# A change to a kernel

A Trainium2 kernel in Tile. Each change is traced through the code before it is run; then its result is given, and at the end why.

## The inputs

From the reference program:

~~~python
D_MODEL = 1024
BATCH = 1
SEQ = 256
DEPTH = 1
CHUNK = 64
Q_BLOCK = 128
EPS = 1e-6
FOX_HEADS = 4
FOX_DIM = 128
GDN_HEADS = 4
GDN_DK = 128
GDN_DV = 128
GDN_CONV = 4
SB_HEADS = 4
SB_DIM = 128
MEM_TOKENS = 256
MEM_HEADS = 4
MEM_DIM = 128
D_FF = 2816
FFN_CONV = 3
N_BRANCH = 3
FOX_W = FOX_HEADS * FOX_DIM
GDN_KW = GDN_HEADS * GDN_DK
GDN_VW = GDN_HEADS * GDN_DV
SB_W = SB_HEADS * SB_DIM
MEM_W = MEM_HEADS * MEM_DIM
IN_SPLITS = (
    FOX_W, FOX_W, FOX_W, FOX_HEADS,
    GDN_KW, GDN_KW, GDN_VW, GDN_HEADS, GDN_HEADS, GDN_VW,
    SB_W, SB_W, SB_W,
    N_BRANCH * D_MODEL,
)
N_IN = sum(IN_SPLITS)
RET_WIDTH = D_MODEL // 2
RET_HEADS = 4
RET_HEAD_DIM = RET_WIDTH // RET_HEADS
CONV_WIDTH = D_MODEL - RET_WIDTH
CONV_GROUPS = 8
CONV_K = 3
MIX_WIDTH = RET_WIDTH + CONV_WIDTH
IN_COLS = 4 * RET_WIDTH + 3 * CONV_WIDTH
CHUNK_2 = 128
ROPE_BASE = 10000.0
N_GROUPS = 8
EXPERTS_PER_GROUP = 8
N_EXPERTS = N_GROUPS * EXPERTS_PER_GROUP
TOP_K = 2
MOE_BLOCK = 128
def setup_inputs(seed=0):
    out = dict(first_inputs(seed))
    for name, value in second_inputs(seed + 1).items():
        if name != "x":
            out[name + "_2"] = value
    return out
def setup_inputs(seed=0):
    import zlib
    import numpy as np
    out = dict(_drawn_inputs(seed))
    spreads = {}
    factors = {'fox_qnorm': 5.192,
     'fox_knorm': 7.632,
     'gdn_onorm': 3.56,
     'gate_bias': 8.0,
     'norm_xq': 8.0,
     'norm_mem': 8.0,
     'mq_norm': 8.0,
     'mk_norm': 8.0,
     'ffn_conv_b': 4.565,
     'ret_gn_w_2': 5.577,
     'norm2_w_2': 3.207,
     'router_g_b_2': 8.0,
     'router_e_b_2': 8.0,
     'final_norm_w_2': 2.845}
    for name, (base, spread) in spreads.items():
        noise = np.random.default_rng([zlib.crc32(name.encode()), seed]).standard_normal(out[name].shape)
        drawn = base * np.exp(spread * noise) if base else spread * noise
        out[name] = __import__('jax').numpy.asarray(drawn.astype(out[name].dtype))
    for name, factor in factors.items():
        out[name] = (out[name] * factor).astype(out[name].dtype)
    return out
~~~

## The kernel

This version passes the check below. Parts that the changes do not touch are left out, as marked.

~~~python
import math
from contextlib import ExitStack
import numpy as np
import concourse.bass as bass
import concourse.tile as tile
from concourse import mybir
from concourse._compat import with_exitstack
F32 = mybir.dt.float32
F32R = mybir.dt.float32r
I32 = mybir.dt.int32
BF16 = mybir.dt.bfloat16
AF = mybir.ActivationFunctionType
# ... lines 13 to 16 left out
P = 128
T = 256
D = 1024
NE = 64
CAP = 32
# ... lines 22 to 39 left out
def _const_tables():
# ... lines 41 to 83 left out
    for c in (c1, c2, c3):
        off, cols, o = {}, [], 0
        for k, v in c.items():
            v = np.asarray(v, dtype=f)
            v = np.broadcast_to(v, (128, v.shape[1]))
            off[k] = (o, v.shape[1])
            cols.append(v)
            o += v.shape[1]
        out.append((off, np.ascontiguousarray(np.concatenate(cols, 1))))
    return out
(C1O, C1V), (C2O, C2V), (C3O, C3V) = _const_tables()
# ... lines 95 to 97 left out
class _Engine:
# ... lines 99 to 101 left out
    def __getattr__(self, op):
        f = getattr(self._r, op)
        def call(*a, **k):
            r = f(*a, **k)
            if "dma" not in op:
                out = k.get("out", a[0] if a else None)
                n = 1
                for d in out.shape[1:]:
# ... lines 110 to 124 left out
class _Sched:
    STALL = "stall"
    def __init__(self):
        self.clk = {"PE": 0.0, "ACT": 0.0, "DVE": 0.0, "POOL": 0.0}
        self.active, self.cur, self.emitted, self.end = [], None, 0, 0.0
        self.fin, self.fin_t = {}, {}
# ... lines 131 to 146 left out
    def step(self, g):
        prev, e0, end0 = self.cur, self.emitted, self.end
# ... lines 149 to 155 left out
        if self.emitted > e0:
            g.ready = max(g.ready, self.end + 0.15)
        done = self.emitted > e0 or not alive
        self.cur, self.end = prev, end0
        return done
    def pump(self):
        for g in self.active[:]:
            for _ in range(4):
# ... lines 164 to 182 left out
    def done(self, name):
        self.fin[name] = self.fin.get(name, 0) + 1
        self.fin_t[name] = max(self.fin_t.get(name, 0.0), self.cur.ready if self.cur else 0.0)
    def wait(self, name, n=1):
        while self.fin.get(name, 0) < n:
# ... lines 188 to 195 left out
        self.tiles, self.per = tiles, per
# ... lines 197 to 209 left out
def kernel_body(ctx: ExitStack, tc: tile.TileContext, I: dict, out: bass.AP):
    nc = tc.nc
    sc = _Sched()
    ACT, DVE, POOL = _Engine(sc, "ACT", nc.scalar), _Engine(sc, "DVE", nc.vector), _Engine(sc, "POOL", nc.gpsimd)
    PE, SP = nc.tensor, nc.sync
    spawn, run, drain, done, wait, banks, STALL = sc.spawn, sc.run, sc.drain, sc.done, sc.wait, sc.banks, sc.STALL
    keep = ctx.enter_context(tc.tile_pool(name="keep", bufs=1))
    psum = ctx.enter_context(tc.tile_pool(name="psum", bufs=1, space=bass.MemoryType.PSUM))
    ctx.enter_context(tc.manual_schedule())
    def bank(tag, counted=True):
        if counted:
            sc.live[tag] += 1
            assert sc.live[tag] <= sc.cap[tag], tag
        return psum.tile([P, 512], F32, name="pb" + tag, tag=tag, bufs=sc.cap[tag])
    def free(*tags):
        for t in tags:
            sc.live[t] -= 1
            assert sc.live[t] >= 0, t
    def dump(name, ap):
        if DBG is not None and name in DBG:
            SP.dma_start(DBG[name], ap)
    def mm(o, l, r, start, stop):
        PE.matmul(o, l, r, start=start, stop=stop, skip_group_check=True)
        n = 1
        for d in r.shape[1:]:
            n *= d
        if r.dtype == F32R:
            sc.charge("PE", 0.00042 * n + 0.008 if n >= 256 else 0.21)
        else:
            sc.charge("PE", max(0.1, 0.00167 * n + 0.01))
    def tr(o, i, idt):
        PE.transpose(o, i, idt)
        sc.charge("PE", 0.11)
# ... lines 243 to 246 left out
    one = keep.tile([P, 1], F32, name="one")
    DVE.memset(one, 1.0)
    dmy = keep.tile([P, 1], F32, name="dmy")
# ... lines 250 to 253 left out
    def copy(o, i, **k):
        ACT.activation(o, i, AF.Copy, **k)
# ... lines 256 to 259 left out
    def split(hi, lo, src):
        copy(hi, src)
        yield
        DVE.tensor_sub(lo, src, hi.bitcast(F32))
    cst3 = keep.tile([P, C3V.shape[1]], F32, name="cst3")
    nc.scalar.dma_start(cst3[:, 0:P], I["cst3"][:, 0:P])
    table(AF.Exp)
    xres = keep.tile([P, 2, D], F32, name="xres", tag="xres")
    def load_x(c):
        s = slice(c * 256, (c + 1) * 256)
        SP.dma_start(xres[:, :, s], I["x"][0, :, s].rearrange("(i p) d -> p i d", p=P))
    pv = keep.tile([P, NPV], F32, name="pv")
    nc.scalar.dma_start(pv, I["pv"])
    rb = keep.tile([P, NRB], F32, name="rb")
    wsm = keep.tile([P, 8, 12], F32, name="wsm")
    def c3(name):
        o, w = C3O[name]
        return cst3[:, o:o + w]
    ident, ones = c3("ident"), c3("ones")
    def pvc(name, j=0, n=1):
        o = PV[name] + j
        return pv[:, o:o + n]
# ... lines 282 to 287 stand in the diff
    def add_ring(pool, n, name, at=0):
        ring[at:at] = [(pool, "%s%d" % (name, r)) for r in range(n)]
    def ring_tile(shape, name="raw"):
        slot = ring.pop(0)
        ring.append(slot)
        return slot[0].tile(shape, F32, name=name, tag=slot[1], bufs=1)
    rawp = ctx.enter_context(tc.tile_pool(name="rawp", bufs=1))
    add_ring(rawp, NRA, "ra")
    specs = []
    def add_chunk(w, r0, nr, c0, ncol, mode):
        specs.append((w[r0:r0 + nr, c0:c0 + ncol].rearrange("(k p) n -> p k n", p=P), nr // P, ncol, mode))
    hi_q, lo_q, pieces = {}, {}, {}
    st = {"hi": 0, "lo": 0, "pos": 0, "raw": None}
    between = {}
    def emit_hi():
        n = st["hi"]
        ap, a, b, mode = specs[n // 2]
        if n % 2 == 0:
            st["raw"] = ring_tile([P, a, b])
# ... lines 307 to 313 left out
            for f in between.pop(n // 2, []):
# ... lines 315 to 321 left out
        copy(hi, src)
        hi_q[n] = (src, hi, sh)
        st["hi"] += 1
    def emit_lo():
# ... lines 326 to 329 left out
        pieces[n] = (hi, lo, sc.clk["DVE"] + 0.15)
        st["lo"] += 1
    def get_piece(held=0):
# ... lines 333 to 336 left out
        sc.clk["PE"] = max(sc.clk["PE"], t)
# ... lines 338 to 392 left out
    wsp = ctx.enter_context(ExitStack())
    xpool = ctx.enter_context(tc.tile_pool(name="xpool", bufs=1, side="right"))
    small = ctx.enter_context(tc.tile_pool(name="small", bufs=1, side="right"))
    wpool = wsp.enter_context(tc.tile_pool(name="wpool", bufs=1, side="right"))
    a1 = ExitStack()
    ap1 = a1.enter_context(tc.tile_pool(name="ap1", bufs=1, side="right"))
    cst1 = ap1.tile([P, C1V.shape[1]], F32, name="cst1")
    between[1] = [lambda: SP.dma_start(wsm, I["wsm"].rearrange("(k p) n -> p k n", p=P)),
                  lambda: SP.dma_start(cst3[:, P:], I["cst3"][:, P:]),
                  lambda: SP.dma_start(rb, I["rb"].to_broadcast([P, NRB]))]
    between[3] = [lambda: SP.dma_start(cst1, I["cst1"])]
# ... lines 404 to 406 left out
    def slot(tag, shape, name, dt):
        sc.live[tag] += 1
        assert sc.live[tag] <= sc.cap[tag], tag
        return ap1.tile(shape, dt, name=name, tag=tag, bufs=sc.cap[tag])
    def s4(shape, name, dt=F32):
        return slot("s4", shape, name, dt)
    def s2(shape, name, dt=F32):
        return slot("s2", shape, name, dt)
    def g2(name):
        return slot("g2", [P, 8, 64], name, F32)
    def new_x():
        return _X([xpool.tile([P, 8, T], F32R, name="xh", tag="xh"), xpool.tile([P, 8, T], F32R, name="xl", tag="xl")], 0)
# ... lines 419 to 422 left out
    def xt_steps(src, c, X, gname, ss):
        yield from banks(1)
        pb = bank("fg")
# ... lines 426 to 432 left out
        for d, k in enumerate(ks):
            if len(X.parts) == 1:
                DVE.tensor_scalar(X[0][:, k], pb[:, d * T:(d + 1) * T], pvc(gname, k), None, op0=ALU.mult)
            else:
                copy(X[0][:, k], pb[:, d * T:(d + 1) * T], scale=pvc(gname, k))
# ... lines 438 to 446 left out
    def rsqrt_ops(t, dst, src, scale):
        a, y, q = t[:, 0], t[:, 1], t[:, 2]
        DVE.tensor_scalar(a, src, scale, EPS, op0=ALU.mult, op1=ALU.add)
        E = POOL
        DVE.tensor_scalar(q.bitcast(I32), a.bitcast(I32), 1, None, op0=ALU.arith_shift_right)
        E.tensor_scalar(y.bitcast(I32), q.bitcast(I32), -1.0, float(0x5f3759df), op0=ALU.mult, op1=ALU.add)
        E.tensor_scalar(a, a, -0.5, None, op0=ALU.mult)
        for r in range(3):
# ... lines 455 to 457 left out
            E.tensor_mul(dst if r == 2 else y, q, y)
    def rsqrt_cols(t, dst, src, scale, cols):
        def each(f):
            for c in cols:
                f(*(v[:, c:c + 1] for v in (t[:, 0], t[:, 1], t[:, 2], dst, src)))
# ... lines 463 to 470 left out
    def rsqrt_steps(dst, src, scale, n):
        t = small.tile([P, 3, n], F32, name="rsq", tag="rsq%d" % n, bufs=4)
        rsqrt_ops(t, dst, src, scale)
        sc.lag(2.0)
        yield
    def rstd_steps(stt, name):
        ss, rstd, rstdB = stt
        s = small.tile([P, 2], F32, name="ssum", tag="ssum", bufs=2)
        DVE.tensor_reduce(s, ss, axis=AX.X, op=ALU.add)
        yield from rsqrt_steps(rstd, s, 1.0 / D, 2)
        yield
        if rstdB is not None:
            yield from banks(1)
            pb = bank("fg")
            for i in range(2):
                mm(pb[:, i * P:(i + 1) * P], rstd[:, i:i + 1].to_broadcast([P, P]), ident, True, True)
            yield
            copy(rstdB, pb[:, :T])
            free("fg")
            yield
        done(name)
# ... lines 492 to 496 left out
    def b2(rb_, n=2):
        return rb_[:, None, :].to_broadcast([P, n, T])
# ... lines 499 to 505 left out
    def tm_piece(pb, W, X, k0, K, first, last):
        while X.ready < k0 + K:
            yield STALL
        for i in range(2):
            for k in range(K):
                s = slice(i * P, (i + 1) * P)
# ... lines 512 to 520 left out
        pb = bank("mm")
# ... lines 522 to 528 left out
        yield from banks(2, "mm")
        pbs = [bank("mm"), bank("mm")]
        yield from need(X, 4)
        yield from tm_piece(pbs[0], get_piece(), X, 0, 4, True, False)
        yield
        W = get_piece()
        yield from tm_piece(pbs[1], get_piece(1), X, 0, 4, True, False)
        yield
        yield from need(X, 8)
        for c in range(2):
            yield from tm_piece(pbs[c], get_piece() if c else W, X, 4, 4, False, True)
            spawn(posts(c, pbs[c]))
            yield
    def chunk_tm(X, post):
        yield from banks(1, "mm")
        pb = bank("mm")
        for h in range(2):
            yield from tm_piece(pb, get_piece(), X, 4 * h, 4, h == 0, h == 1)
            if h == 1:
                spawn(post(pb))
# ... lines 549 to 554 stand in the diff
            emit_lo()
        elif c < 2:
            load_x(c)
        spawn(xt_steps(xres, c, X0, "norm_mix", None))
        drain()
    def rstd0_steps():
        for c in range(4):
            squares(xres, c, st0[0])
            yield
        yield from rstd_steps(st0, "rstd0")
    spawn(rstd0_steps())
    rstd, rstdB = st0[1], st0[2]
    t_ = {}
    def fmt(name, shape):
        if name not in t_:
            yield from banks(1, "s4")
            t_[name] = s4(shape, name)
    def norm_sums(srcs, pb):
        sqs = []
# ... lines 574 to 588 left out
    def norm_steps(items, inv, name):
        n = 8 * len(items)
        yield from banks(1)
        pb = bank("fg")
        yield from norm_sums([x for x, _, _ in items], pb)
# ... lines 594 to 597 left out
        for t, (x, gain, f) in enumerate(items):
            for p in range(2):
                yield from banks(1)
                pb = bank("fg")
                for q in range(4):
                    c = 8 * t + 4 * p + q
                    mm(pb[:, q * P:(q + 1) * P], r[:, c:c + 1].to_broadcast([P, P]), ident, True, True)
# ... lines 605 to 609 left out
        for _ in items:
            done(name)
    for n, w in (("gdn_conv", 48), ("gate_bias", 24)):
        DVE.tensor_scalar(pvc(n, 0, w), pvc(n, 0, w), 0.5, None, op0=ALU.mult)
# ... lines 614 to 616 left out
    def post_fm(name, c, pb):
        yield from wait("rstd0")
        if name != "gt":
            yield from fmt(name, [P, 4, T])
            dst = t_[name][:, 2 * c:2 * c + 2, :]
        src = r2(pb)
        if name in ("fq", "fk", "sk"):
            DVE.tensor_mul(dst, src, b2(rstdB))
            free("mm")
        elif name == "sq":
            DVE.scalar_tensor_tensor(dst, src, SC, b2(rstdB), op0=ALU.mult, op1=ALU.mult)
            free("mm")
        elif name == "gz":
            yield from banks(1, "s2")
            y = s2([P, 2, T], "zt")
            DVE.scalar_tensor_tensor(dst, src, 0.5, b2(rstdB), op0=ALU.mult, op1=ALU.mult)
            free("mm")
            yield
            act(y, dst, AF.Tanh)
            yield
            DVE.scalar_tensor_tensor(dst, y, 1.0, dst, op0=ALU.add, op1=ALU.mult)
            free("s2")
        elif name in ("gq", "gk", "gv"):
# ... lines 640 to 648 left out
            for d in range(2):
                copy(y[:, d], pad[:, d, 3:], scale=pvc("gdn_conv", 3 * 12 + ct + d))
# ... lines 651 to 658 left out
            act(dst, y, AF.Tanh)
            yield
            DVE.scalar_tensor_tensor(dst, dst, 1.0, y, op0=ALU.add, op1=ALU.mult)
# ... lines 662 to 672 left out
        done(name)
    def post_tm(name, c, pb):
        yield from wait("rstd0")
        yield from fmt(name, [P, 2, 512])
        dst = t_[name]
        for i in range(2):
            copy(dst[:, i, c * 256:(c + 1) * 256], pb[:, i * T:(i + 1) * T], scale=rstd[:, i:i + 1])
        free("mm")
        yield
        done(name)
    wsmr = []
    def smalls():
        yield from banks(1)
        pb = bank("fg")
# ... lines 687 to 707 left out
        def rbb(n):
            return rb[:, None, RB[n]:RB[n] + 4].to_broadcast([P, 2, 4])
# ... lines 710 to 720 left out
        DVE.tensor_scalar(bt, bt, 1.0, None, op0=ALU.add)
# ... lines 722 to 724 left out
        DVE.scalar_tensor_tensor(lf[:, :, 4:8], lf[:, :, 4:8], -1.0, ea[:, None, :].to_broadcast([P, 2, 4]),
# ... lines 726 to 728 left out
        done("smalls")
    def blocks(o, l, r, q0, q1):
        for q in range(q0, q1):
            for a in range(2):
                s = slice(a * 64, a * 64 + 64)
                mm(o[s, q * 64:(q + 1) * 64], l[s, q], r[s, q] if len(r.shape) == 3 else r[s], True, True)
    def gdn():
# ... lines 736 to 742 left out
        DVE.tensor_mul(rG, c1("triL")[:, None, :].to_broadcast([P, 8, 64]), g8[:, :, None].to_broadcast([P, 8, 64]))
# ... lines 744 to 758 left out
        DVE.tensor_sub(nd, r2(pg, 8), gcs[:, 0:8, None].to_broadcast([P, 8, 64]))
        free("fg", "fg")
        dT, dC = g2("dT"), nd
        DVE.tensor_add(dT, nd, c1("dmT")[:, None, :].to_broadcast([P, 8, 64]))
        DVE.tensor_sub(dC, c1("dm")[:, None, :].to_broadcast([P, 8, 64]), nd)
# ... lines 764 to 773 left out
        DVE.tensor_mul(dC, dC, be8[:, :, None].to_broadcast([P, 8, 64]))
# ... lines 775 to 781 left out
        for r, p in ((ck, pk), (cq, pq)):
            for i in range(2):
                for h in range(4):
                    for a in range(2):
                        s = slice(i * P + a * 64, i * P + a * 64 + 64)
                        c = slice((i * 4 + h) * 64, (i * 4 + h + 1) * 64)
# ... lines 788 to 793 left out
        eyeb = c1("eye")[:, None, :].to_broadcast([P, 8, 64])
        L1 = g2("Lm")
        DVE.tensor_mul(L1, L, c1("M1")[:, None, :].to_broadcast([P, 8, 64]))
# ... lines 797 to 800 left out
        done("aT")
        def lm(b):
            m = g2("Lm")
            POOL.tensor_mul(m, L, c1("M%d" % b)[:, None, :].to_broadcast([P, 8, 64]))
# ... lines 805 to 808 left out
        pb = bank("fg")
# ... lines 810 to 812 left out
        copy(rs(U), pb)
        free("fg")
        yield
        for b in (2, 4, 8, 16, 32):
# ... lines 817 to 825 left out
            copy(V[:, 4:8], r2(pb, 8)[:, 4:8])
# ... lines 827 to 853 left out
        for i in range(2):
            for h in range(4):
                for a in range(2):
                    s = slice(a * 64, a * 64 + 64)
# ... lines 858 to 860 left out
        for a in range(2):
            copy(wT[:, a].rearrange("p a b -> p (a b)"), pw[a])
        free("fg", "fg")
        yield
        for i in range(2):
            yield from banks(1)
            pb = bank("fg")
            for h in range(4):
                for a in range(2):
                    s = slice(a * 64, a * 64 + 64)
                    mm(pb[s, h * P:(h + 1) * P], U[s, i * 4 + h], vb[s, i, h * P:(h + 1) * P], True, True)
            yield
            copy(u[:, i], pb)
# ... lines 874 to 878 left out
        for n in range(4):
            i, a = divmod(n, 2)
            s = slice(a * 64, a * 64 + 64)
# ... lines 882 to 911 left out
            if n < 3:
                Sn = g2("St").rearrange("p a b -> p (a b)").rearrange("p (a b) -> p a b", a=4)
                if n:
                    DVE.tensor_mul(Sn, Sp, et[:, 16 + n * 4:20 + n * 4, None].to_broadcast([P, 4, P]))
# ... lines 916 to 924 left out
    def gdn_qg():
# ... lines 926 to 932 left out
        for i in range(2):
            yield from banks(2, "s2")
            rQ = s2([P, 4, P], "rQ")
            DVE.tensor_mul(rQ, c1("triB")[:, None, :].to_broadcast([P, 4, P]),
                           glog[:, i, 4:8, None].to_broadcast([P, 4, P]))
# ... lines 938 to 951 left out
        for i in range(2):
            for what in "kv":
# ... lines 954 to 959 left out
                for d, w in ((kbg, "be"), (ktl, "et")) if what == "k" else ((vb, "beta"),):
                    DVE.tensor_mul(r2(d[:, i], 4), r2(pb, 4), sm[w][:, i * 4:i * 4 + 4, None].to_broadcast([P, 4, P]))
                free("fg")
                yield
                done("tm")
# ... lines 965 to 969 left out
    def gdn_out(i, po):
# ... lines 971 to 977 left out
        on = sq
        DVE.tensor_mul(on, r2(po, 4), r[:, 1, :, None].to_broadcast([P, 4, P]))
# ... lines 980 to 982 left out
        pb = bank("fg")
# ... lines 984 to 994 left out
        if sc.fin.get("yb", 0) == 1:
            free("s4")
        yield
        done("yb")
    def softmax_tail(Sb, hs, nk, vt, y, qs, scale=None, vwait=None):
# ... lines 1000 to 1002 left out
        for pb, hh in Sb:
            n = len(hh)
            DVE.tensor_reduce(mx[:, hh[0]:hh[0] + n], r2(pb[:, :n * N], n), axis=AX.X, op=ALU.max, negate=True)
# ... lines 1006 to 1011 left out
        for pb, hh in Sb:
            yield from banks(1, "s2")
            pt = s2([P, len(hh), N], "pexp")
            for q, h in enumerate(hh):
# ... lines 1016 to 1018 left out
            Pb.append((pt, hh))
            yield
        DVE.reciprocal(sm[:, hs[0]:hs[0] + len(hs)], sm[:, hs[0]:hs[0] + len(hs)])
        for pt, hh in Pb:
            DVE.tensor_mul(pt, pt, sm[:, hh[0]:hh[0] + len(hh), None].to_broadcast([P, len(hh), N]))
# ... lines 1024 to 1027 left out
        per = 512 // (n * P)
        for k0 in range(0, nk, per):
# ... lines 1030 to 1032 left out
            for kt in range(k0, k0 + m):
                for pt, hh in Pb:
                    for q, h in enumerate(hh):
# ... lines 1036 to 1038 left out
            if k0 + m == nk:
                free(*["s2" for _ in Pb])
            yield from banks(1, "s2")
            t = s2([P, m * n, P], "pT")
            if k0 == 0:
                copy(rs(t), pb[:, :m * n * P])
# ... lines 1045 to 1068 left out
    def fox(i):
        lf, fq, fk = t_["logf"], t_["fq"], t_["fk"]
        N = (i + 1) * P
        per = 512 // N
# ... lines 1073 to 1075 left out
        for pb, hh in Sb:
            for q, h in enumerate(hh):
# ... lines 1078 to 1080 left out
                mm(o, lf[:, 0, h:h + 1].to_broadcast([P, P]), cst1[:, oT:oT + N], False, False)
                if i == 1:
                    mm(o[:, P:], lf[:, 1, h:h + 1].to_broadcast([P, P]), c1("ntri"), False, False)
                mm(o[:, i * P:], identr, mfoxr, False, True)
                yield
        yield from softmax_tail(Sb, [0, 1, 2, 3], i + 1, lambda: t_["fv"], "ya", slice(i * P, (i + 1) * P),
                                vwait=("fv", 2))
        yield
        done("ya")
# ... lines 1090 to 1094 left out
    def stick():
# ... lines 1096 to 1153 left out
        done("yc")
# ... lines 1155 to 1159 left out
    def bg_a1():
        for n, (name, c, mode) in enumerate(order):
# ... lines 1162 to 1164 left out
            if n == 5:
                copy(identr, c1("ident"))
                copy(mfoxr, c1("mfox"))
                copy(msbr, c1("msb"))
            if n == 2:
                for x in range(2):
                    wsmr.append(small.tile([P, 8, 12], F32R, name="wsm%d" % x))
                copy(wsmr[0], wsm)
# ... lines 1173 to 1190 left out
    def post_mix(b, n, ct, pb):
# ... lines 1192 to 1199 left out
        DVE.scalar_tensor_tensor(t, g, 1.0, r2(pb), op0=ALU.add, op1=ALU.mult)
# ... lines 1201 to 1209 left out
        for d in range(2):
            k = ct + d
            copy(mixT[0][:, k], m[:, d], scale=0.5)
# ... lines 1213 to 1255 left out
    def mem_prep():
# ... lines 1257 to 1262 left out
        g = sc.cur
        g.ready = sc.clk["PE"] + 8.0
# ... lines 1265 to 1278 left out
    while mixT.ready < 8:
        sc.force()
# ... lines 1281 to 1290 left out
    def post_mk(c, pb):
# ... lines 1292 to 1295 left out
        done("mk")
    def post_mq(c, pb):
# ... lines 1298 to 1301 left out
        done("mq%d" % c)
        done("mq")
    def post_mv(c, pb):
        for i in range(2):
            copy(mv[:, i, c * 256:(c + 1) * 256], pb[:, i * T:(i + 1) * T], scale=stm[1][:, i:i + 1])
        free("mm")
        yield
        done("mv%d" % c)
    rq = {}
    def mq_norm(c):
# ... lines 1312 to 1314 left out
        sq, pb = s4([P, 2, T], "nsq"), bank("fg")
# ... lines 1316 to 1325 left out
        done("rq%d" % c)
# ... lines 1327 to 1338 left out
    def cross_tail(c, i, pb):
        hs = [2 * c, 2 * c + 1]
        yield from softmax_tail([(pb, hs)], hs, 2, lambda: mv, ym, slice(i * P, (i + 1) * P),
                                scale=(lambda h: rq[c][:, 2 * (h % 2) + i:2 * (h % 2) + i + 1], wait("rq%d" % c)), vwait=("mv%d" % c, 1))
        yield
        done("ym%d" % c)
        if sc.fin.get("ym0", 0) == 2:
            ym.ready = 4 if sc.fin.get("ym1", 0) == 2 else 2
# ... lines 1347 to 1379 left out
        pb = bank("mm")
# ... lines 1381 to 1385 left out
    pools = {}
    def to_ffn():
        dump("x2", xres)
        a1.close()
        rawB = ctx.enter_context(tc.tile_pool(name="rawB", bufs=1))
        add_ring(rawB, NRB2, "rb", 2)
        pools["a2"] = ExitStack()
        pools["ap2"] = pools["a2"].enter_context(tc.tile_pool(name="ap2", bufs=1, side="right"))
    gx = {}
    def post_up(f, pbs):
        yield from wait("rstd2")
        ap2 = pools["ap2"]
        ys = []
# ... lines 1399 to 1406 left out
        for w in range(2):
# ... lines 1408 to 1412 left out
            ys.append(y)
# ... lines 1414 to 1419 left out
        act(ys[0], ys[0], AF.Silu)
        yield
        DVE.tensor_mul(ys[0], ys[0], ys[1])
# ... lines 1423 to 1425 left out
        yield from split(gh, gl, ys[0])
        gx[f] = (gh, gl)
        yield
        done("g%d" % f)
    accs = []
    def down_part(f, kk, hf, W):
        gh, gl = gx[f]
        c = slice(hf * 512, hf * 512 + 512)
        for i in range(2):
            s = slice(i * P, (i + 1) * P)
            mm3(accs[2 * i + hf], (gh[:, kk, s], gl[:, kk, s]), (W[0][:, 0, c], W[1][:, 0, c]), f == 0 and kk == 0,
                f == NF - 1 and kk == 1)
    def ffn_end(hf):
        c = slice(hf * 512, hf * 512 + 512)
        for i in range(2):
            DVE.tensor_add(xres[:, i, c], xres[:, i, c], accs[2 * i + hf])
            free("fg")
        for q in range(2):
            spawn(xt_steps(xres, 2 * hf + q, X3[0], "norm1_w_2", st3[0]))
    X3 = [None]
    st3 = new_stats("n1")
    def bg_ffn():
        to_ffn()
        for f in range(NF + 2):
# ... lines 1450 to 1472 left out
            if f > 1:
                yield from wait("g%d" % (f - 2))
                if f == 2:
                    yield from banks(4)
                    accs.extend(bank("fg") for _ in range(4))
                if f == NF:
                    X3[0] = new_x()
                if f < NF + 1:
                    for kk in range(2):
                        W = get_piece()
                        for hf in range(2):
                            down_part(f - 2, kk, hf, W)
                            yield
                else:
                    W = [get_piece(), get_piece(1)]
                    for hf in range(2):
                        for kk in range(2):
                            down_part(f - 2, kk, hf, W[kk])
                            yield
                        ffn_end(hf)
                        yield
    run(bg_ffn())
    X3 = X3[0]
    spawn(rstd_when(X3, st3, "rstd3"))
    rstd3, rstdB3 = st3[1], st3[2]
    def to_m2():
        dump("x3", xres)
        pools["a2"].close()
        px = wsp.enter_context(tc.tile_pool(name="px", bufs=1, side="right"))
        for x, nm in enumerate(("xrch", "xrcl")):
# ... lines 1503 to 1516 stand in the diff
    def c2(name):
        o, w = C2O[name]
        return pools["cst2"][:, o:o + w]
    def w2(shape, name):
        return pools["ap3"].tile(shape, F32, name=name, tag="r2", bufs=6)
    def tables():
        yield from wait("rstd3")
        DVE.tensor_mul(rt["cr"], c2("cos"), rstdB3)
        DVE.tensor_mul(rt["sr"], c2("sin"), rstdB3)
        DVE.tensor_mul(rt["r2B"], rstdB3, rstdB3)
        yield
        done("tables")
    cv = {}
    xrc = _X([None, None], 0)
    def post_m2(name, c, pb):
        src = r2(pb)
        yield from wait("tables")
        if name in ("q", "k"):
            s = SC if name == "q" else 1.0
            dst = rt[name][:, 2 * c:2 * c + 2]
            t = w2([P, 2, T], "rot")
            for o in (0, 64):
                i = 64 - o
                DVE.scalar_tensor_tensor(t[o:o + 64], src[i:i + 64], s,
                                         rt["sr"][i:i + 64, None, :].to_broadcast([64, 2, T]), op0=ALU.mult, op1=ALU.mult)
            DVE.scalar_tensor_tensor(dst, src, s, b2(rt["cr"]), op0=ALU.mult, op1=ALU.mult)
            free("mm")
            DVE.tensor_add(dst, dst, t)
        elif name in ("v", "g"):
            for i in range(2):
                act(rt[name][:, i, c * 256:(c + 1) * 256], src[:, i], AF.Silu if name == "g" else AF.Copy,
                    scale=rstd3[:, i:i + 1])
            free("mm")
        elif name == "gc":
            cv["gc"] = w2([P, 2, T], "gcr")
            DVE.tensor_mul(cv["gc"], src, b2(rt["r2B"]))
            free("mm")
        elif name == "u":
            pad = pools["ap3"].tile([P, 2, T + 2], F32, name="mpad", tag="mpad", bufs=1)
# ... lines 1556 to 1561 left out
            for d in range(2):
                copy(y[:, d], pad[:, d, 2:], scale=pvc("conv_w_2", 8 + 2 * c + d))
# ... lines 1564 to 1569 left out
            done("cy%d" % c)
# ... lines 1571 to 1581 left out
        done("m_" + name)
    def retention():
# ... lines 1584 to 1586 left out
        q, k, v = rt["q"], rt["k"], rt["v"]
# ... lines 1588 to 1595 left out
        for h in range(4):
            copy(kdt[:, h], pk[:, h * P:(h + 1) * P], scale=c2("kd")[:, h:h + 1])
# ... lines 1598 to 1615 left out
        copy(rs(stt), pk)
        free("fg")
        yield
        for n in range(2):
            yield from banks(1)
            po = bank("fg")
            for h in range(4):
                c = slice(h * P, (h + 1) * P)
                mm(po[:, c], sT[n][:, c], v[:, n, c], True, n == 0)
                if n:
                    mm(po[:, c], qd[:, h], stt[:, h], False, True)
            spawn(ret_out(n, po))
            yield
    def ret_out(n, po):
        o3 = r2(po, 4)
        m = small.tile([P, 3, 4], F32, name="gnm", tag="gnm", bufs=2)
        DVE.tensor_reduce(m[:, 0], o3, axis=AX.X, op=ALU.add)
        DVE.tensor_scalar(m[:, 0], m[:, 0], 1.0 / 128, None, op0=ALU.mult)
        oc = w2([P, 4, P], "oc")
        DVE.tensor_sub(oc, o3, m[:, 0, :, None].to_broadcast([P, 4, P]))
        free("fg")
        yield
        sq = w2([P, 4, P], "osq2")
        ACT.activation(rs(sq), rs(oc), AF.Square)
        yield
        DVE.tensor_reduce(m[:, 1], sq, axis=AX.X, op=ALU.add)
        yield from rsqrt_steps(m[:, 2], m[:, 1], 1.0 / 128, 4)
# ... lines 1643 to 1648 stand in the diff
        for h in range(4):
            tr(pb[:, h * P:(h + 1) * P], oc[:, h], ident)
        yield
        y = sq
        DVE.tensor_mul(y, r2(pb, 4), pv[:, PV["ret_gn_w_2"]:PV["ret_gn_w_2"] + 4, None].to_broadcast([P, 4, P]))
        free("fg")
        yield
        yield from split(xrc[0][:, 0:4, n * P:(n + 1) * P], xrc[1][:, 0:4, n * P:(n + 1) * P], y)
        yield
        done("ret")
        if sc.fin["ret"] == 2:
            xrc.mark(0)
            xrc.mark(2)
    def bg_m2():
        to_m2()
        for n, (name, c) in enumerate(M2):
            yield from banks(1, "mm")
            pb = bank("mm")
            for h in range(2):
# ... lines 1668 to 1673 left out
                if h == 1:
                    spawn(post_m2(name, c, pb))
                yield
    run(bg_m2())
    x4 = {}
    class X4T:
        def __getitem__(self, idx):
            k = idx[1]
            if k not in x4:
                x4[k] = small.tile([P, T], F32, name="x4T", tag="rstdB", bufs=2)
            return x4[k]
    X4 = _X([X4T()], 0)
    st4 = new_stats("n2", False)
    while xrc.ready < 8:
        sc.force()
    pools["a3"].close()
    mp = ctx.enter_context(tc.tile_pool(name="mp", bufs=1))
    wrt = mp.tile([P, 8, 72], F32, name="wrt")
    nc.gpsimd.dma_start(wrt, I["wrt"].rearrange("(k p) n -> p k n", p=P))
# ... lines 1693 to 1701 stand in the diff
        DVE.tensor_add(xres[:, :, s], xres[:, :, s], r2(pb))
        free("mm")
        yield
        if c:
            yield from wait("lg", 4 * c)
        yield from xt_steps(xres, c, X4, "norm2_w_2", st4[0])
        yield
        if not plg:
            yield from banks(1)
            plg.append(bank("fg"))
        for k in (2 * c, 2 * c + 1):
            for i in range(2):
                mm(plg[0][:, i * 72:(i + 1) * 72], x4[k][:, i * P:(i + 1) * P], wrt[:, k], sc.fin.get("lg", 0) == 0, False)
                done("lg")
    def bg_o2():
        for c in range(4):
            yield from chunk_tm(xrc, lambda pb: post_o2(c, pb))
    run(bg_o2())
    drain()
    dump("x4", xres)
    wg, wu, wd = I["w_gate_2"][0], I["w_up_2"][0], I["w_down_2"][0]
    chunks = {}
    nload = [0]
    seq = []
    for e in range(NE + 1):
        seq += [(e, r) for r in range(4) if e < NE] + [(e - 1, r) for r in (4, 5) if e > 0]
    def load_chunks(upto):
        while nload[0] < min(upto, 6 * NE):
            e, r = seq[nload[0]]
            if r < 4:
                src = (wg, wu)[r % 2][e].rearrange("(p k) n -> p k n", p=P)[:, (r // 2) * 4:(r // 2) * 4 + 4, :]
                t = ring_tile([P, 4, 512])
            else:
                src = wd[e, (r - 4) * 256:(r - 3) * 256, :].rearrange("(k p) n -> p k n", p=P)
                t = ring_tile([P, 2, D])
            SP.dma_start(t, src)
# ... lines 1738 to 1746 stand in the diff
    DVE.tensor_reduce(s_, st4[0], axis=AX.X, op=ALU.add)
    rsqrt_cols(mp.tile([P, 3, 2], F32, name="rsdt"), rsd, s_, 1.0 / D, (0, 1))
    table(AF.Exp)
    pb = plg[0]
    def mt(shape, name):
        return mp.tile(shape, F32, name="r_" + name)
    lg = mt([P, 2, 72], "lg")
    for i in range(2):
        DVE.scalar_tensor_tensor(lg[:, i], pb[:, i * 72:(i + 1) * 72], rsd[:, i:i + 1],
                                 rb[:, RB["router_g_b_2"]:RB["router_g_b_2"] + 72], op0=ALU.mult, op1=ALU.add)
    free("fg")
    s8 = [P, 2, 8]
    def bc8(t):
        return t[:, :, None].to_broadcast(s8)
    prio = c3("prio")
    def first_max(dst, v, name):
        m, q, pm = mt([P, 2], name + "m"), mt(s8, name + "q"), mt([P, 2], name + "p")
        DVE.tensor_reduce(m, v, axis=AX.X, op=ALU.max)
        for i in range(2):
            DVE.scalar_tensor_tensor(q[:, i], v[:, i], m[:, i:i + 1], prio, op0=ALU.is_equal, op1=ALU.mult)
        DVE.tensor_reduce(pm, q, axis=AX.X, op=ALU.max)
        DVE.tensor_tensor(dst, q, bc8(pm), op=ALU.is_equal)
# ... lines 1769 to 1772 left out
    DVE.tensor_mul(em, lg[:, :, 8:72].rearrange("p i (g e) -> p i g e", g=8),
                   gsel[:, :, :, None].to_broadcast([P, 2, 8, 8]))
# ... lines 1775 to 1782 left out
    DVE.tensor_mul(M, gsel[:, :, :, None].to_broadcast([P, 2, 8, 8]), m8[:, :, None, :].to_broadcast([P, 2, 8, 8]))
# ... lines 1784 to 1796 left out
    R1 = mt([P, 2, 64], "R1")
    DVE.scalar_tensor_tensor(R1, pr[:, 0:128].rearrange("p (i e) -> p i e", i=2), 1.0, M64, op0=ALU.add, op1=ALU.mult)
    def gates():
        DVE.tensor_reduce(gz, gp, axis=AX.X, op=ALU.add)
        DVE.tensor_reduce(ez, ep, axis=AX.X, op=ALU.add)
        DVE.reciprocal(gz, gz)
        DVE.reciprocal(ez, ez)
        DVE.tensor_mul(ep, ep, bc8(ez))
        g8, den = mt(s8, "g8"), mt([P, 2], "den")
        DVE.tensor_mul(g8, ep, m8)
        DVE.tensor_reduce(den, g8, axis=AX.X, op=ALU.add)
        DVE.reciprocal(den, den)
        DVE.tensor_mul(den, den, gz)
        DVE.tensor_mul(g8, g8, bc8(den))
        DVE.tensor_mul(G.rearrange("p i (g e) -> p i g e", g=8), gsel[:, :, :, None].to_broadcast([P, 2, 8, 8]),
                       g8[:, :, None, :].to_broadcast([P, 2, 8, 8]))
        DVE.scalar_tensor_tensor(Gov, R1, CAP + 0.5, G, op0=ALU.is_gt, op1=ALU.mult)
        DVE.tensor_reduce(cm, pr[:, 128:192], axis=AX.X, op=ALU.max)
        DVE.tensor_scalar(nov, cm, CAP + 0.5, float(NE), op0=ALU.is_gt, op1=ALU.mult)
    G, Gov, cm = mt([P, 2, 64], "G"), mt([P, 2, 64], "Gov"), mt([P, 1], "cm")
    nov = mp.tile([P, 1], I32, name="nov")
    mb = ctx.enter_context(tc.tile_pool(name="mb", bufs=1, side="right"))
    NR = len(ring)
    io = c3("io")
# ... lines 1821 to 1832 stand in the diff
            pb = bank("mm", False)
            for k in range(4):
                for i in range(2):
                    mm(pb[:, k * P:(k + 1) * P], xk[:, i, :, kh * 4 + k], oh[:, i].rearrange("p e s -> p (e s)"),
                       i == 0, i == 1)
# ... lines 1838 to 1847 stand in the diff
        S = small.tile([P, T], F32, name="Se", tag="sqj", bufs=2)
        ACT.copy(S, pb[:, :T])
        return S
    def overflow():
        n = nc.values_load(nov[0:1, 0:1], min_val=0, max_val=NE,
                           skip_runtime_bounds_check_because="it is 0 or the number of experts")
        tT, ab, wt_ = ring_tile([P, 8, T]), ring_tile([P, 2, 8, P]), ring_tile([P, 2, D])
        a, b, w = ab[:, 0], ab[:, 1], wt_[:, 0]
        dg = small.tile([P, 2, P], F32, name="dg", tag="rstdB", bufs=2)
        for i in range(2):
            DVE.tensor_scalar(dg[:, i], ident, rsd[:, i:i + 1], None, op0=ALU.mult)
        with tc.For_i(0, n) as ei:
            gc = small.tile([P, 2, 1], F32, name="ov_g", tag="ssum", bufs=2)
            DVE.tensor_copy(gc, Gov[:, :, bass.ds(ei, 1)])
            for k in range(8):
                pb = bank("mm", False)
                for i in range(2):
                    mm(pb[:, i * P:(i + 1) * P], xk[:, i, :, k], dg[:, i], True, True)
                DVE.tensor_scalar(tT[:, k], pb[:, 0:T], pvc("norm2p", k), None, op0=ALU.mult)
            for f in range(4):
                c = slice(f * P, (f + 1) * P)
                SP.dma_start(a, wg[bass.ds(ei, 1)].rearrange("o (p k) n -> p (o k) n", p=P)[:, :, c])
                SP.dma_start(b, wu[bass.ds(ei, 1)].rearrange("o (p k) n -> p (o k) n", p=P)[:, :, c])
                SP.dma_start(w, wd[bass.ds(ei, 1), c, :].rearrange("o p n -> p (o n)"))
                pb = bank("mm", False)
                for x, wt in enumerate((a, b)):
                    for k in range(8):
                        mm(pb[:, x * T:(x + 1) * T], wt[:, k], tT[:, k], k == 0, k == 7)
                hh = mb.tile([P, T], F32, name="ov_h", tag="hh", bufs=2)
                ACT.activation(hh, pb[:, 0:T], AF.Silu)
                DVE.tensor_mul(hh, hh, pb[:, T:])
                for i in range(2):
                    for hf in range(2):
                        po = bank("mm", False)
                        mm(po, hh[:, i * P:(i + 1) * P], w[:, hf * 512:(hf + 1) * 512], True, True)
                        t = wt_[:, 1, hf * 512:(hf + 1) * 512]
                        DVE.tensor_scalar(t, po, gc[:, i], None, op0=ALU.mult)
                        DVE.tensor_add(Y[2 * i + hf], Y[2 * i + hf], t)
    def gate_up(e):
        xt = xg[e // 4]
        ck_ = [chunks.pop((e, r)) for r in range(4)]
        gu = bank("mm", False)
        es = slice((e % 4) * CAP, (e % 4 + 1) * CAP)
        for k in range(8):
            for q in range(4):
                w = ck_[(k // 4) * 2 + q // 2]
                mm(gu[q * 32:(q + 1) * 32, 0:256], xt[:, k, es], w[:, k % 4, (q % 2) * 256:(q % 2) * 256 + 256],
                   k == 0, k == 7)
        h = mb.tile([P, 256], F32, name="hh", tag="hh", bufs=2)
        act(h[64:], gu[0:64, 0:256], AF.Silu)
        DVE.tensor_mul(h[64:], h[64:], gu[64:, 0:256])
        return h
    def turn(h):
        pt = bank("fg", False)
        for c in range(2):
            tr(pt[:, c * 64:(c + 1) * 64], h[64:, c * P:(c + 1) * P], ident[64:, 64:])
        gT = mb.tile([P, 2, 64], F32, name="gT", tag="gT", bufs=2)
# ... lines 1905 to 1930 stand in the diff
    ys, gT = {}, None
    for e in range(NE):
        load_chunks(4 * e + 2 * max(0, e - 1) + NR)
        h = gate_up(e)
        nxt = gather(e // 4 + 1) if e % 4 == 3 and e < NE - 1 else iter(())
        next(nxt, None)
        if 0 < e < NE - 1:
            down(e - 1, gT)
# ... lines 1939 to 1945 stand in the diff
                    mm(Y[2 * i + hf], ident, xres[:, i, hf * 512:(hf + 1) * 512], True, False)
        if e == NE - 2:
            fin = ring_tile([P, 2, D])
# ... lines 1949 to 1964 stand in the diff
    DVE.tensor_reduce(fr[:, 0], fs, axis=AX.X, op=ALU.add)
    rsqrt_cols(ft, fr[:, 1], fr[:, 0], 1.0 / D, (0, 1))
    for i in range(2):
        for hf in range(2):
            s = slice(hf * 512, (hf + 1) * 512)
            if hf:
                DVE.tensor_scalar(xout[:, i, s], xout[:, i, s], fr[:, 1, i:i + 1], None, op0=ALU.mult)
            else:
                copy(xout[:, i, s], xout[:, i, s], scale=fr[:, 1, i:i + 1])
            SP.dma_start(out[0, i * P:(i + 1) * P, s], xout[:, i, s])
def prepare(inputs):
    a = {k: np.ascontiguousarray(np.asarray(v)) for k, v in inputs.items()}
    pvv = np.concatenate([a[n].reshape(-1, 128) for n, _ in PV_ITEMS], 0).T
    arrays = {"pv": np.concatenate([pvv, a["norm2_w_2"].reshape(128, 8)], 1),
              "rb": np.concatenate([a[n].reshape(1, -1) for n, _ in RB_ITEMS], 1),
              "wsm": np.ascontiguousarray(np.concatenate([a["w_in"][0][:, O_FF:O_FF + 4], a["w_in"][0][:, O_GB:O_GB + 4],
                                                          a["w_in"][0][:, O_GA:O_GA + 4]], 1)),
              "wrt": np.ascontiguousarray(np.concatenate([a["router_g_w_2"][0],
                                                          a["router_e_w_2"][0].transpose(1, 0, 2).reshape(D, 64)], 1)),
              "cst1": C1V, "cst2": C2V, "cst3": C3V}
# ... lines 1985 to 1989 left out
def kernel(**inputs):
# ... lines 1991 to 1995 left out
    aps = {n: nc.dram_tensor(f"in_{n}_dram", v.shape, mybir.dt.from_np(v.dtype), kind="ExternalInput").ap()
# ... lines 1997 to 2002 left out
~~~

## The check

Each version is built for the chip and then run in the instruction-level simulator with its race detector on. The run must end, and the outputs must be finite and agree with the reference within bounds. A version can fail by a data race, a semaphore race, a deadlock, NaN or inf, wrong values, a read of memory that it has not written, or a refusal by the build. The simulator fills memory that was never written with NaN and refuses most reads of bytes that still belong to an earlier tile. Tile gives a tile its slot at its first write; tiles of one tag take their slots in the order in which the code first writes them, while other ready work may be reordered; a deadlock over slots is found when the kernel is built.

## Change 1, to the kernel above

~~~diff
--- before.py
+++ after.py
@@ -282,6 +282,12 @@
     eps = keep.tile([P, 1], F32, name="eps")
     DVE.memset(eps, EPS)
     SC = float(np.float32(128 ** -0.5))
+    wk = keep.tile([P, P], BF16, name="wk")
+    DVE.memset(wk, 1.0)
+    def warm(n):
+        pb = bank("mm", False)
+        for _ in range(n):
+            nc.tensor.matmul(pb, wk, wk[:, None, :].to_broadcast([P, 4, P]), start=True, stop=True, skip_group_check=True)
     LOOK = 3
     NRA, NRB2, NRC, NRD = 4, 6, 4, 5
     ring = []
@@ -549,6 +555,7 @@
             yield
     X0 = new_x()
     st0 = new_stats("mix")
+    warm(10)
     for c in range(4):
         if c == 2:
             emit_hi()
@@ -1503,14 +1510,16 @@
             xrc.parts[x] = px.tile([P, 8, T], F32R, name=nm)
         pools["a3"] = ExitStack()
         ap3 = pools["ap3"] = pools["a3"].enter_context(tc.tile_pool(name="ap3", bufs=1, side="right"))
-        pools["cst2"] = ap3.tile([P, C2V.shape[1]], F32, name="cst2")
+        pools["a3r"] = ExitStack()
+        ap3r = pools["a3r"].enter_context(tc.tile_pool(name="ap3r", bufs=1, side="right"))
+        pools["cst2"] = ap3r.tile([P, C2V.shape[1]], F32, name="cst2")
         nc.gpsimd.dma_start(pools["cst2"], I["cst2"])
-        qk = ap3.tile([P, 8, T], F32, name="rqk", tag="qk")
+        qk = ap3r.tile([P, 8, T], F32, name="rqk", tag="qk")
         rt["q"], rt["k"] = qk[:, 0:4], qk[:, 4:8]
         for n in ("v", "g"):
-            rt[n] = ap3.tile([P, 2, 512], F32, name="r" + n, tag="r" + n)
+            rt[n] = ap3r.tile([P, 2, 512], F32, name="r" + n, tag="r" + n)
         for n in ("r2B", "cr", "sr"):
-            rt[n] = ap3.tile([P, T], F32, name=n)
+            rt[n] = (ap3 if n == "r2B" else ap3r).tile([P, T], F32, name=n)
         spawn(tables())
         spawn(retention())
     rt = {}
@@ -1643,6 +1652,10 @@
         yield from wait("m_g", 2)
         DVE.tensor_mul(oc, oc, m[:, 2, :, None].to_broadcast([P, 4, P]))
         DVE.tensor_mul(rs(oc), rs(oc), rt["g"][:, n])
+        done("rg")
+        if sc.fin["rg"] == 2:
+            pools["a3r"].close()
+            add_ring(ctx.enter_context(tc.tile_pool(name="rawC", bufs=1)), 3, "rc", 8)
         yield
         yield from banks(1)
         pb = bank("fg")
@@ -1693,9 +1706,8 @@
     stri, onesb = mp.tile([P, P], BF16, name="strib"), mp.tile([P, P], BF16, name="onesb")
     POOL.tensor_copy(stri, c3("stri"))
     POOL.tensor_copy(onesb, ones)
-    rawC = ctx.enter_context(tc.tile_pool(name="rawC", bufs=1))
-    add_ring(rawC, NRC, "rc", 8)
-    ring[12:12] = [(xpool, "xh"), (xpool, "xl")]
+    add_ring(ctx.enter_context(tc.tile_pool(name="rawD", bufs=1)), 1, "rd", 13)
+    ring[13 + 1:13 + 1] = [(xpool, "xh"), (xpool, "xl")]
     plg = []
     def post_o2(c, pb):
         s = slice(c * 256, (c + 1) * 256)
@@ -1738,9 +1750,10 @@
             chunks[e, r] = t
             nload[0] += 1
     load_chunks(len(ring))
+    warm(31)
     wsp.close()
-    rawD = ctx.enter_context(tc.tile_pool(name="rawD", bufs=1))
-    add_ring(rawD, NRD, "rd")
+    rawE = ctx.enter_context(tc.tile_pool(name="rawE", bufs=1))
+    add_ring(rawE, 5, "re")
     load_chunks(len(ring))
     rsd = mp.tile([P, 2], F32, name="rsd")
     s_ = mp.tile([P, 2], F32, name="s4s")
@@ -1821,12 +1834,14 @@
     Y = [bank("fg", False) for q in range(4)]
     xg = {}
     xk = xres.rearrange("q i (p k) -> q i p k", k=8)
-    def onehot(dst, q4):
+    def each4(v, e0, n):
+        return v[:, :, e0:e0 + n, None].to_broadcast([P, 2, 4, CAP])
+    def onehot(dst, e0, n=4):
         DVE.tensor_tensor(dst, io.rearrange("p (e s) -> p e s", e=4)[:, None].to_broadcast([P, 2, 4, CAP]),
-                          R1[:, :, q4 * 4:q4 * 4 + 4, None].to_broadcast([P, 2, 4, CAP]), op=ALU.is_equal)
+                          each4(R1, e0, n), op=ALU.is_equal)
     def gather(q4):
         oh = mb.tile([P, 2, 4, CAP], F32, name="oh", tag="oh", bufs=1)
-        onehot(oh, q4)
+        onehot(oh, 4 * q4)
         DVE.tensor_mul(oh, oh, rsd[:, :, None, None].to_broadcast([P, 2, 4, CAP]))
         xt = xg[q4] = mb.tile([P, 8, P], F32, name="xt", tag="xt", bufs=1)
         for kh in range(2):
@@ -1838,10 +1853,10 @@
             DVE.tensor_mul(xt[:, kh * 4:kh * 4 + 4], r2(pb, 4),
                            pvc("norm2p", kh * 4, 4)[:, :, None].to_broadcast([P, 4, P]))
             yield
-    def weights_of(q4):
+    def weights_of(e0, n=4):
         S4 = small.tile([P, 2, 4, CAP], F32, name="S4", tag="rstdB", bufs=2)
-        onehot(S4, q4)
-        DVE.tensor_mul(S4, S4, G[:, :, q4 * 4:q4 * 4 + 4, None].to_broadcast([P, 2, 4, CAP]))
+        onehot(S4, e0, n)
+        DVE.tensor_mul(S4, S4, each4(G, e0, n))
         pb = bank("mm", False)
         for i in range(2):
             tr(pb[:, i * P:(i + 1) * P], S4[:, i].rearrange("p e s -> p (e s)"), ident)
@@ -1905,26 +1920,31 @@
         DVE.tensor_copy(rs(gT), pt[:, 0:P])
         return gT
     def down(e, gT, between=None):
-        dn = bank("fg" if between else "mm", False)
+        dn = bank("fg" if e == NE - 1 else "mm", False)
         for hf in range(2):
-            if hf and between:
-                between()
             w = chunks.pop((e, 4 + hf))
             for c in range(2):
                 for q in range(4):
                     mm(dn[q * 32:(q + 1) * 32, 0:256], gT[:, c, hf * 32:(hf + 1) * 32],
                        w[:, c, q * 256:(q + 1) * 256], hf == 0 and c == 0, hf == 1 and c == 1)
+            if hf == 0 and between:
+                between()
+        if e == NE - 1:
+            overflow()
+            y = mb.tile([P, 512], F32, name="yl", tag="xt", bufs=1)
+            for q in range(4):
+                (DVE.tensor_copy if q % 2 else ACT.copy)(y[q // 2 * 64:q // 2 * 64 + 32, q % 2 * 256:q % 2 * 256 + 256],
+                                                         dn[q * 32:(q + 1) * 32, 0:256])
+            return y
         if e % 4 == 0:
             ys[e // 4] = mb.tile([P, D], F32, name="ye", tag="ye", bufs=1)
         y = ys[e // 4][(e % 4) * CAP:(e % 4 + 1) * CAP]
         for q in range(4):
             (DVE.tensor_copy if q % 2 else ACT.copy)(y[:, q * 256:(q + 1) * 256], dn[q * 32:(q + 1) * 32, 0:256])
-    def combine_one(q4, S, i, hf):
-        mm(Y[2 * i + hf], S[:, i * P:(i + 1) * P], ys[q4][:, hf * 512:(hf + 1) * 512], False, q4 == NE // 4 - 1)
-    def combine(q4, S):
+    def combine(q4, S, r0=0, r1=P):
         for i in range(2):
             for hf in range(2):
-                combine_one(q4, S, i, hf)
+                mm(Y[2 * i + hf], S[r0:r1, i * P:(i + 1) * P], ys[q4][r0:r1, hf * 512:(hf + 1) * 512], False, False)
     for _ in gather(0):
         pass
     gates()
@@ -1939,7 +1959,7 @@
         next(nxt, None)
         gT, g0 = turn(h), gT
         if e % 4 == 1:
-            S = weights_of(e // 4)
+            S = weights_of(e - 1)
         if e == 3:
             for i in range(2):
                 for hf in range(2):
@@ -1949,16 +1969,23 @@
             nc.gpsimd.dma_start(fin[:, 0], I["fnw"].to_broadcast([P, D]))
         if e == NE - 1:
             xout = ring_tile([P, 2, D])
+            warm(0)
             down(e - 1, g0)
-            down(e, gT, overflow)
+            yl = down(e, gT, lambda: (combine(e // 4, Sq, 64, 96), warm(0)))
+        if e % 4 == 2:
+            Sq = S
+        if e == NE - 2:
+            combine(e // 4, Sq, 0, 64)
+            Sl = weights_of(NE - 1, 1)
         if e % 4 == 0 and e > 0:
             combine(e // 4 - 1, Sq)
-        if e % 4 == 3:
-            Sq = S
     fs, fr, ft = mt([P, 2, 2], "fs"), mt([P, 2, 2], "fr"), mt([P, 3, 2], "ft")
     for i in range(2):
         for hf in range(2):
-            combine_one(NE // 4 - 1, Sq, i, hf)
+            c = slice(hf * 64, hf * 64 + 32)
+            mm(Y[2 * i + hf], Sl[c, i * P:(i + 1) * P], yl[c], False, True)
+    for i in range(2):
+        for hf in range(2):
             s = slice(hf * 512, (hf + 1) * 512)
             ACT.activation(fin[:, 1, s], Y[2 * i + hf], AF.Square, accum_out=fs[:, i, hf:hf + 1])
             DVE.tensor_mul(xout[:, i, s], Y[2 * i + hf], fin[:, 0, s])
~~~

### Trace

1. The diff, hunk by hunk.
 - `wk` [P,P] BF16 in `keep`, plus `warm(n)`: n BF16 matmuls into an uncounted "mm" bank.
 - `warm(10)` before the first `xt_steps`.
 - `to_m2`: new pool `ap3r` on the right above `ap3`. It takes cst2, rqk, v, g, cr and sr; r2B stays in `ap3`.
 - `ret_out`: at the second "rg", `a3r` closes and `rawC` opens with 3 slots at ring index 8.
 - Before `post_o2`: `rawD` with 1 slot at 13, then xh and xl at 14.
 - `warm(31)`; `rawE` with 5 slots at 0.
 - `onehot`, `weights_of` and `each4` take a start expert and n.
 - `down`: "fg" bank only for expert 63; the hook comes after half 0; `overflow()` comes after both halves; `yl` [P,512] uses tag "xt".
 - `combine` takes a row range.
 - Main loop: Sq is set at e%4==2, expert pairs are combined at e=62, and `Sl` is used after the loop.

2. `warm`. `DVE.memset(wk, 1.0)` writes every byte of `wk` before `warm(10)` reads it, and Tile orders DVE to PE. Stationary is [128,128]; moving is `wk[:, None, :].to_broadcast([P, 4, P])`, 4*128 = 512 columns; output is [128,512] F32, 2048 bytes, exactly one bank, within the 512-column limit. Nobody reads the result. Could it spoil an accumulation in that bank? Each matmul starts a group, and later "mm" users begin with `first`/start True, which the Trainium skill's PSUM page gives as clearing the bits of that bank. At `warm(31)` all `post_o2` work has passed `drain()`, and the logits live in an "fg" bank. Nothing is damaged.

3. `warm(0)` calls `bank("mm", False)` and issues no matmul. That tile is never written, and a slot comes with the first write, so it holds no bank. No live count moves, because counted is False. It is odd code without an effect on data.

4. `a3r` lifetime. Right-side order in `to_m2`: px, a3, a3r; `a3r` closes before `a3`, so the stack order holds. Who reads the moved tiles after the close?
 - cr and sr: `post_m2` for q and k.
 - q, k, v: `retention`.
 - g: `DVE.tensor_mul(rs(oc), rs(oc), rt["g"][:, n])`, the line just before `done("rg")`.
 - cst2: `tables` and `retention`.
 `retention` spawns `ret_out(1, ...)` only after its last printed matmul `mm(po[:, c], qd[:, h], stt[:, h], False, True)`. At count 2 both g reads have been issued. r2B, which a later "gc" piece may read, stayed in `ap3`. oc and sq come from `w2` in `ap3`, which is still open. No printed reader comes after the close. `retention`'s waits are in left-out lines, but its reads precede its spawn.

5. Does `a3r` always close before `a3`? `pools["a3"].close()` follows `while xrc.ready < 8`, and `xrc.mark(0)` needs `sc.fin["ret"] == 2`, which comes after both "rg". Yes. It closes once only, because "rg" reaches 2 once.

6. Space at the close. Freed: qk 8 KiB, v and g 4 KiB each, cr and sr 1 KiB each, giving 18 KiB plus cst2, whose width is in left-out lines. Taken: 3 slots of 8 KiB = 24 KiB. The difference needs 6 KiB from cst2 or slack. cos and sin alone are 2 KiB; retention decay tables would add more. The total cannot be formed from the printed lines, so this stays a small risk.

7. Ring. Before the close there are 4+6 = 10 slots. Inserting 3 at index 8 gives 13, then rd at 13 gives 14, then xh and xl give 16, and 5 at index 0 give 21, equal to the old 4+6+4+2+5. Could inserting while `emit_hi` is rotating break a slot? Each slot is its own tag with bufs=1, and `ring_tile` only pops and appends; the period just grows. `load_chunks(len(ring))` loads 16, a full turn, so rawE at index 0 receives chunks 16 to 20 and chunk 21 returns to chunk 0's slot. FIFO holds.

8. Tail slots. Expert e's chunks start at sequence 6e-2. At e=62 the limit is 248+122+21 = 391, above 384, so all are loaded. `fin` replaces chunk 363 = (59,5), `xout` 364 = (61,0), and the overflow tiles 365 to 367 = (61,1..3). All of these were consumed by e=61. No slot cycle.

9. Combine schedule.
 - e=1: `S = weights_of(0)`. e=2: Sq = S. e=4: `down(3)` and then `combine(0, Sq)` over 128 rows; experts 0 to 3 are written.
 - e=5: S is new while Sq keeps group 0 until e=6. e=8: combine(1).
 - e=60: combine(14). e=61: S = group 15. e=62: `down(61)`, Sq = S, `combine(15, Sq, 0, 64)`; rows 0..63 are experts 60 and 61, written at e=61 and 62.
 - e=63: `down(62, g0)` writes rows 64..95; the hook then combines 64:96.
 Expert 63 makes no write to ys, and rows 96..127 are not read. No expert is counted twice.

10. `Sl = weights_of(63, 1)`. "sqj" has 2 bufs: Sl takes the slot of group 14's S, last read at e=60, while group 15's Sq is in the other. `each4(R1, 63, 1)` broadcasts one column over 4 groups. `io` must hold the same s+1 numbers in each group, since it is compared with each expert's own R1. So each 32-row block of the transpose is expert 63's slots, and blocks 0 and 64 are both right.

11. `yl`. q=0,1 go to partitions 0..31, columns 0 and 256; q=2,3 go to 64..95. So yl[0:32] is columns 0..511 and yl[64:96] is 512..1023, matching `c = slice(hf * 64, hf * 64 + 32)` for Y[2i+hf]. All bytes read are written. Tag "xt" with 1 buf: the previous tile xg[15] was last read in `gate_up(63)`, earlier in the code. No deadlock.

12. PE row tiles. The PSUM page warns that different row tiles must not write one bank at once. Rows 64 (hook) and row 0 (final) both reach Y[0] and Y[2], but the final matmuls wait for the `yl` copies, which wait for half 1 of `down(63)`, issued after the hook. The final row-0 and row-64 matmuls use different Y banks. Start partitions 0 and 64 are legal.

13. `overflow` now runs after the down matmuls. Its `DVE.tensor_add` into Y comes before the final accumulating matmuls, with the bits already set since e=3, so they add onto it. dn is in "fg" while the loop uses "mm", so dn survives. Stop True comes last, then ACT and DVE read Y.

14. The forecast is a pass. The riskiest new access is the early close of `a3r` with rawC laid over it, closed by `if sc.fin["rg"] == 2` after the last g read. What remains is the unseen space total and the builder's view of the 3-D moving operand in `warm`.

Verdict before the run: it passes the check (chance of passing: 84 in 100).

### Result

The version passed the check.

## Why change 1 passed

A near version failed with a data race:

~~~text
PsumBankConflict: PSUM bank conflict (core 0): PE WRITE(pbfg_8333) and the earlier PE WRITE(pbfg_8333) both use PSUM bank 3, partitions 0-31, and nothing orders them: the earlier instruction is PE instruction #9026 and engine PE is only synchronized with PE instructions through #9025. PSUM collision: two Tensor Engine matmuls from different row tiles (stationary operands at SBUF partitions 0 and 32, tiling mode 32x128) write the same PSUM bank quadrant (partitions 0-127 and 0-127) without ordering. The PE array runs different row tiles of one tiling mode concurrently; on trn2 this is NRT error 1004 (PSUM_COLLISION) at 4 or more fp32 columns per matmul and silently wrong sums at 1-2 columns.
[cut]
~~~

From that version to this one (the hunks that bear on the fault; 3 others are left out):

~~~diff
--- before.py
+++ after.py
@@ -1928,10 +1928,12 @@
                     mm(dn[q * 32:(q + 1) * 32, 0:256], gT[:, c, hf * 32:(hf + 1) * 32],
                        w[:, c, q * 256:(q + 1) * 256], hf == 0 and c == 0, hf == 1 and c == 1)
-            if hf == 0 and e == NE - 1:
-                warm(6)
+            if hf == 0 and between:
+                between()
         if e == NE - 1:
-            y = mb.tile([P, 256], F32, name="yl", tag="hh", bufs=2)
-            ACT.copy(y[:, 0:P], dn[:, 0:P])
-            DVE.tensor_copy(y[:, P:], dn[:, P:256])
+            overflow()
+            y = mb.tile([P, 512], F32, name="yl", tag="xt", bufs=1)
+            for q in range(4):
+                (DVE.tensor_copy if q % 2 else ACT.copy)(y[q // 2 * 64:q // 2 * 64 + 32, q % 2 * 256:q % 2 * 256 + 256],
+                                                         dn[q * 32:(q + 1) * 32, 0:256])
             return y
         if e % 4 == 0:
@@ -1969,18 +1969,21 @@
             nc.gpsimd.dma_start(fin[:, 0], I["fnw"].to_broadcast([P, D]))
         if e == NE - 1:
-            Sl = weights_of(e, 1)
             xout = ring_tile([P, 2, D])
+            warm(0)
             down(e - 1, g0)
-            combine(e // 4, Sq, 3 * CAP)
-            yl = down(e, gT)
+            yl = down(e, gT, lambda: (combine(e // 4, Sq, 64, 96), warm(0)))
+        if e % 4 == 2:
+            Sq = S
+        if e == NE - 2:
+            combine(e // 4, Sq, 0, 64)
+            Sl = weights_of(NE - 1, 1)
         if e % 4 == 0 and e > 0:
             combine(e // 4 - 1, Sq)
-        if e % 4 == 2:
-            Sq = S
     fs, fr, ft = mt([P, 2, 2], "fs"), mt([P, 2, 2], "fr"), mt([P, 3, 2], "ft")
     for i in range(2):
-        for q in range(4):
-            c = slice(q * 32, (q + 1) * 32)
-            mm(Y[2 * i + q // 2][:, (q % 2) * 256:(q % 2) * 256 + 256], Sl[c, i * P:(i + 1) * P], yl[c], False, True)
+        for hf in range(2):
+            c = slice(hf * 64, hf * 64 + 32)
+            mm(Y[2 * i + hf], Sl[c, i * P:(i + 1) * P], yl[c], False, True)
+    for i in range(2):
         for hf in range(2):
             s = slice(hf * 512, (hf + 1) * 512)
~~~

The easiest place to break is the tail, where expert 63's K=32 matmuls add into the four Y banks. The near version looped `for q in range(4)` with `c = slice(q * 32, (q + 1) * 32)` into `Y[2 * i + q // 2]`. So q=0 and q=1, at stationary rows 0 and 32, wrote one bank back to back, in different columns. The message reports this: two PE writes to one "pbfg" tile, rows 0 and 32, tiling mode 32x128. Of the matmuls printed, only q=0 and q=1 of that loop put K=32 pieces at rows 0 and 32 into one bank.

The deciding rule, in the message and on the Trainium skill's PSUM page, is that different row tiles of one tiling mode must not write one bank quadrant unordered.

Here `c = slice(hf * 64, hf * 64 + 32)` with `Y[2 * i + hf]` gives each bank one row tile: row 0 for Y[0] and Y[2], row 64 for Y[1] and Y[3]. The `yl` copies place the data to match.

The hook's `combine(e // 4, Sq, 64, 96)` also hits Y[0] and Y[2] at row 64. The final matmuls read `yl`, whose copies wait for half 1 of `down(63)`, issued after the hook, and TensorE matmuls complete in program order. The earlier `combine(e // 4, Sq, 0, 64)` is separated from the hook by `gate_up(63)` and `turn`, whose transposes wait for `h`.

On a chip. No chip run of this version is shown, and a pass in the simulator leaves that open.

The trace in hindsight. The forecast was right. Step 12 decided it: it names the row-tile rule, the different Y banks, and the wait on the `yl` copies. It does not test the e=62 `combine(e // 4, Sq, 0, 64)` against the hook's row 64; the transposes of `turn`, waiting on `h`, order that pair. The pass settles the space sum left open in step 6 and the 3-D moving operand of `warm`. Step 10's layout of `io` and step 4's account of `retention`'s waits rested on left-out lines.

To carry over. When a matmul is cut into K=32 pieces at different start partitions, list the PSUM bank and quadrant of each piece: two row tiles of one tiling mode may share a bank quadrant only if a wait, fed by the first piece or by a matmul after it, or an explicit drain stands between them; disjoint columns do not help.
